# A change to a kernel

A Trainium2 kernel in Tile. Each change is traced through the code before it is run; then its result is given, and at the end why.

## The inputs

From the reference program:

~~~python
D_MODEL = 1024
BATCH = 1
SEQ = 512
DEPTH = 1
CTX_LEN = 256
GRID_W = 64
M_HEADS = 4
M_WIDTH = D_MODEL
M_HEAD_DIM = M_WIDTH // M_HEADS
CHUNK = 64
H_WIDTH = D_MODEL
HY_ORDER = 2
HY_EMB = 33
HY_BANDS = (HY_EMB - 1) // 2
HY_FILTER_WIDTH = 64
DECAY_TARGET = 1e-2
FAST_DECAY_PCT = 0.3
SLOW_DECAY_PCT = 1.5
SHORT_CONV = 3
D_FF = ((8 * D_MODEL + 3 * 256 - 1) // (3 * 256)) * 256
EPS = 1e-6
NEG = -1e30
K_OFF = 0
V_OFF = M_WIDTH
G_OFF = 2 * M_WIDTH
Q_OFF = G_OFF + 4 * M_HEADS
O_OFF = Q_OFF + M_WIDTH
HY_OFF = O_OFF + M_WIDTH
MG_OFF = HY_OFF + 3 * H_WIDTH
N_IN = MG_OFF + 2 * D_MODEL
R_O = O_OFF - Q_OFF
R_HY = HY_OFF - Q_OFF
R_GM = MG_OFF - Q_OFF
R_GH = R_GM + D_MODEL
kernel_name = "hybrid_mlstm_hyena_diffusion_block"
~~~

The reference program's inputs, by name, type and shape:

~~~text
x: float32 [1, 512, 1024]
c: float32 [1, 1024]
ctx: float32 [1, 256, 1024]
c_ctx: float32 [1024]
w_ada: float32 [1, 1024, 6144]
b_ada: float32 [1, 6144]
norm1_g: float32 [1, 1024]
w_in: float32 [1, 1024, 9232]
b_in: float32 [1, 9232]
kq_conv_w: float32 [1, 3, 2048]
kq_conv_b: float32 [1, 2048]
m_norm_g: float32 [1, 1024]
hy_conv_w: float32 [1, 3, 3072]
hy_conv_b: float32 [1, 3072]
hy_w1: float32 [1, 33, 64]
hy_b1: float32 [1, 64]
hy_w2: float32 [1, 64, 64]
hy_b2: float32 [1, 64]
hy_w3: float32 [1, 64, 64]
hy_b3: float32 [1, 64]
hy_w4: float32 [1, 64, 4096]
hy_freq: float32 [1, 64]
hy_decay: float32 [1, 2, 2, 1024]
hy_skip: float32 [1, 2, 1024]
w_pm: float32 [1, 1024, 1024]
w_ph: float32 [1, 1024, 1024]
w_out: float32 [1, 1024, 1024]
norm2_g: float32 [1, 1024]
ffn_w1: float32 [1, 1024, 2816]
ffn_w3: float32 [1, 1024, 2816]
ffn_w2: float32 [1, 2816, 1024]
final_g: float32 [1024]
~~~

## The kernel

This version passes the check below. Parts that the changes do not touch are left out, as marked.

~~~python
import math
from contextlib import contextmanager
import numpy as np
import concourse.bass as bass
import concourse.tile as tile
from concourse import mybir
F32 = mybir.dt.float32
F32R = mybir.dt.float32r
AF = mybir.ActivationFunctionType
ALU = mybir.AluOpType
PSUM = bass.MemoryType.PSUM
DRAM = bass.MemoryType.DRAM
D = 1024
SEQ = 512
CTX = 256
ROW = 64
NH = 4
DH = 256
DFF = 2816
KT = D // 128
FT = DFF // 128
EPS = 1e-6
NEG = -1e30
EMB = 33
SCRATCH = 8192
FW = 64
OFF_K, OFF_V, OFF_G, OFF_Q = 0, 1024, 2048, 2064
OFF_O = OFF_Q + D
OFF_H = OFF_O + D
OFF_GM = OFF_H + 3 * D
OFF_GH = OFF_GM + D
TWO_PI_HI = 6.28125
TWO_PI_LO = 2.0 * math.pi - 6.28125
MAGIC = 12582912.0
PI_IN = 3.1415925
VECS = [("cc", (KT, 2)), ("negt", (4,)), ("bin", (64,)), ("convw", (40, 3)), ("convb", (40,)), ("bada", (48, 2)),
# ... lines 37 to 72 left out
def lay_out(inp):
    a = {k: np.asarray(v) for k, v in inp.items()}
    c = shape_constants()
    def feat(x):
        t = x.shape[0]
        return x.T.reshape(KT, 128, t).transpose(1, 0, 2)
    def cols(v):
        return v.reshape(-1, 128).T
    def ftiles(w):
        k, f = w.shape
        return w.reshape(k // 128, 128, f // 128, 128).transpose(2, 1, 0, 3)
# ... lines 84 to 108 left out
    c["convb"] = cols(np.concatenate([kqb, hb]))
    def two(w):
        r, k = w.shape
        o = np.zeros((2, r, 2, k), np.float32)
        o[0, :, 0] = o[1, :, 1] = w
        return o.reshape(2 * r, 2 * k)
# ... lines 115 to 127 left out
    c["w1"] = ftiles(a["ffn_w1"][0])
    c["w3"] = ftiles(a["ffn_w3"][0])
    c["w2"] = ftiles(a["ffn_w2"][0])
    c["vecs"] = np.concatenate([c.pop(k).reshape(128, -1) for k, _ in VECS], 1)
    net = np.zeros((128, 256 + 128 + 128 + 256 + 4), np.float32)
    at = 0
# ... lines 134 to 140 left out
def build(nc, tc, I, out, dbg=None):
    from contextlib import ExitStack
    st = ExitStack()
    def pool(name, bufs=1, space=None, **kw):
        if space is not None:
            kw["space"] = space
        return tc.tile_pool(name=name, bufs=bufs, **kw)
    P0 = st.enter_context(pool("p0"))
    PW = st.enter_context(pool("pw"))
    psG = st.enter_context(pool("psg", 4, PSUM))
    psH = st.enter_context(pool("psh", 4, PSUM))
    PD = st.enter_context(pool("pd", 1, DRAM))
    act, dve, pe, gp = nc.scalar, nc.vector, nc.tensor, nc.gpsimd
    dma = nc.sync.dma_start
    store = nc.gpsimd.dma_start
    uid = [0]
    PR = [0]
    BUFS = {"hb": 6, "K": 2, "cx2": 2, "wr": 4, "dx": 6, "dy": 6, "st": 3, "s2": 6, "big": 16, "uh": 2, "ul": 2, "hTh": 8, "hTl": 8, "wa": 4}
    HOME = {}
    def T(p, shape, dt=F32, tag=None, bufs=None):
        uid[0] += 1
        p = HOME.get(tag, p)
        bufs = BUFS.get(tag, bufs)
        kw = {} if bufs is None else {"bufs": bufs}
        nm = f"{tag or 't'}_{uid[0]}"
        return p.tile(list(shape), dt, tag=tag or nm, name=nm, **kw)
    tails = []
    NQ, XA, AH, AQ, W0 = 4, (False, False), (2, 2), 2, (3, 0)
    def place(p, *tags):
        for tag, shape in tags:
            T(p, shape, F32, tag, 1)
    def bank(p=None):
        return T(p or psH, [128, 512], F32, "bank")
    def dump(name, ap):
        if dbg is not None and name in dbg:
            dma(dbg[name], ap)
    def load(p, key, shape, tag=None, src=None):
        t = T(p, shape, F32, tag or key)
        dma(t[:], I[key] if src is None else src)
        return t
    def split(hi, lo, x):
        act.activation(hi, x, AF.Copy)
        dve.tensor_sub(lo, x, hi.bitcast(F32))
    def store_halves(x, hi, dst):
        act.activation(hi.bitcast(F32R), x, AF.Copy)
        dve.tensor_sub(x.bitcast(F32R), x, hi)
        store(dst[0], hi)
        store(dst[1], x)
    def load_halves(hi, lo, src):
        gp.dma_start(hi, src[0].bitcast(F32R))
        gp.dma_start(lo, src[1].bitcast(F32R))
    def both(t, *at):
        return [t[(slice(None), i) + at] for i in range(2)]
    def mm3(o, wh, wl, xh, xl, first, last):
        pe.matmul(o, wh, xh, start=first, stop=False)
        pe.matmul(o, wh, xl, start=False, stop=False)
        return pe.matmul(o, wl, xh, start=False, stop=last)
    WMAX = 1088
    def wsplit(src, shape):
        n = int(np.prod(shape[1:]))
        raw = T(PW, [128, WMAX], F32, "wr")
        hi = T(PW, [128, WMAX], F32R, "wh", 4)
        lo = T(PW, [128, WMAX], F32R, "wl", 4)
        def view(t):
            v = t[:, :n]
            return v if len(shape) == 2 else v.rearrange("p (a b) -> p a b", a=shape[1])
        with tc.high_priority(PR[0]):
            if isinstance(src, list):
                for s, sl in src:
                    dma(view(raw)[:, :, sl], s)
            else:
                dma(view(raw), src)
            split(hi[:, :n], lo[:, :n], raw[:, :n])
        return view(hi), view(lo)
# ... lines 215 to 217 left out
    vec, at = {}, 0
# ... lines 219 to 224 left out
    n1g, n2g, fing, mng = (vec[k] for k in ("n1g", "n2g", "fing", "mng"))
# ... lines 226 to 233 left out
    modT = T(P0, [128, 6, KT, 2], F32, "modT")
    silc = None
    FT_K, FT_Q, FT_O, FT_H, FT_GM, FT_GH = 0, 8, 16, 24, 48, 56
    CV_K, CV_Q, CV_H = 0, 8, 16
# ... lines 238 to 253 left out
    raws = []
    def ada_slots(p, half):
        def rows(tag, n=2):
            return [T(p, [128, 512], F32, tag)[:] for _ in range(n)]
        slots = [rows("hTh"), rows("hTh"), rows("hTl"), rows("hTl")]
# ... lines 259 to 267 left out
        return slots
    def ada_load(p, half, slots):
        units = {}
        for kp in range(KT // 2):
            for a in range(2):
                if half == 0 and (kp, a) == W0:
                    dma(raws[0][:, :1024].rearrange("p (a b) -> p a b", a=KT), I["win"][FT_Q])
                u = slots.pop(0)
                for b in range(2):
                    dma(u[b], I["wada1"][half, kp, a, :, 2 * b : 2 * b + 2].rearrange("p a b -> p (a b)"))
                    for kk in range(2):
                        units[2 * kp + kk, 2 * a + b] = u[b][:, 256 * kk : 256 * kk + 256]
        return units
    def ada_first(p, half, units, tag):
        ps = bank()
        for k in range(KT):
# ... lines 284 to 304 left out
        def wada(j):
            w = T(PW, [128, WMAX], F32, "wr")[:, :D]
            dma(w, I["wada"][j])
            return w
# ... lines 309 to 320 left out
    def ada_row():
        th = T(PW, [128, WMAX], F32, "wr")[:, :D]
        dma(crow[:], I["crow"].broadcast_to([128, D]))
        act.activation(th, crow[:], AF.Tanh, scale=0.5)
        dve.tensor_scalar_mul(crow[:], crow[:], 0.5)
        dve.scalar_tensor_tensor(crow[:], th, 1.0, crow[:], op0=ALU.add, op1=ALU.mult)
    def rms_bcast(sums, nblk, pbank, p, tag):
        v = T(PW, [128, 8], F32, "rv", 2)
        for i, c in enumerate(sums if isinstance(sums, list) else [sums]):
            dve.tensor_scalar(v[:, i : i + c.shape[-1]], c, 1.0 / D, EPS, op0=ALU.mult, op1=ALU.add)
        r = T(PW, [128, 8], F32, "rr", 2)
        gp.tensor_tensor(r[:, :nblk], v[:, :nblk], negh[:, :nblk], op=ALU.pow)
        for b in range(nblk):
            pe.matmul(pbank[:, 128 * b : 128 * b + 128], r[:, b : b + 1].broadcast_to([128, 128]), ident, start=True, stop=True)
    def sq_sums(acc, x, k, nblk, p, tag, ps=None):
        n = 128 * nblk
        if k == 0:
            act.activation(acc[:, :n], x, AF.Square)
        else:
            sq = T(p, [128, 512], F32, tag)
            act.activation(sq[:, :n], x, AF.Square)
            dve.tensor_add(acc[:, :n], acc[:, :n], sq[:, :n])
        if k == KT - 1:
            for b in range(nblk):
                pe.matmul(ps[:, b : b + 1], acc[:, 128 * b : 128 * b + 128], ones[:, 0:1], start=True, stop=True)
    def filter_network(p, net):
        zT, w1, w2 = net[: 2 * EMB, :256], net[: 2 * EMB, 256:384], net[:, 384:512]
        w3, vec = net[:, 512:768].rearrange("p (a b) -> p a b", a=2), net[:, 768:772]
        F = T(p, [128, 4, SEQ], F32, "hb")
# ... lines 350 to 375 left out
    def spectrum_load(p, o, c):
        dec, skip = spectrum_vectors(p, o, c)
        act.activation(dec[:], dec[:], AF.Abs)
        return dec, skip, wsplit(I["hw4"][o, c].rearrange("p f n -> p (f n)"), [128, 512])
    def spectrum_vectors(p, o, c):
        dec = T(p, [128, 512], F32, "fd", 1)
        dma(dec[:], I["hdec"][o, c].rearrange("a f n -> a (f n)").broadcast_to([128, 512]))
        skip = T(p, [1, 256], F32, "fs", 1)
        dma(skip[:], I["hskip"][o, c])
        return dec, skip
    def filter_spectrum(p, pk, stack, negt, tabs, o, c, loaded):
# ... lines 387 to 402 left out
        sh = T(p, [128, 2, 4, 256], F32R, "hb")
        sl = T(p, [128, 2, 4, 256], F32R, "hb")
# ... lines 405 to 407 left out
        def acc(o_, terms):
            for i, (t, s, r) in enumerate(terms):
                mm3(o_, th[:, t], tl[:, t], sh[:, s, r], sl[:, s, r], i == 0, i == len(terms) - 1)
        def cosr(r):
            return 2 * r
        def nsin(r):
            return 2 * r + 1
# ... lines 415 to 425 left out
        flat = ee[:].rearrange("p e r n -> p e (r n)")
# ... lines 427 to 431 left out
        K = T(pk, [128, 2, 4, 256], F32, "K")
# ... lines 433 to 436 left out
    def long_conv(p, uh, ul, K, tabs, inv, mid, lag):
        th, tl = tabs
        ih, il = inv
        F = [None] * 4
        ee = T(p, [128, 4, 2, 256], F32, "hb")
        flat = ee[:].rearrange("p e r n -> p e (r n)")
        for a, b in ((0, 2), (1, 3)):
            F = []
# ... lines 445 to 453 left out
        X = T(p, [128, 2, 4, 256], F32, "hb")
# ... lines 455 to 466 left out
        Y = T(p, [128, 2, 4, 256], F32, "hb")
        dve.tensor_sub(Y[:, 0], t1[:, 0], t1[:, 1])
        dve.tensor_add(Y[:, 1], t2[:, 0], t2[:, 1])
        PM = T(p, [128, 2, 2, 2, 256], F32, "hb")
        dve.tensor_add(PM[:, 0], Y[:, :, 0:2], Y[:, :, 2:4])
        dve.tensor_sub(PM[:, 1], Y[:, :, 0:2], Y[:, :, 2:4])
        G = T(p, [128, 4, 2, 256], F32, "hb")
        P_, R_ = PM[:, 0, :, 0], PM[:, 0, :, 1]
        M_, S_ = PM[:, 1, :, 0], PM[:, 1, :, 1]
# ... lines 476 to 483 left out
        for r in range(4):
            split(Gh[:, r], Gl[:, r], G[:, r])
        mid()
        ys = []
        with behind(lag):
            for q in range(2):
                y = bank()
                for r in (2 * q, 2 * q + 1):
                    o_ = y[:, 256 * (r % 2) : 256 * (r % 2) + 256]
                    for i in range(2):
                        mm3(o_, ih[:, 2 * r + i], il[:, 2 * r + i], Gh[:, r, i], Gl[:, r, i], i == 0, i == 1)
                ys.append(y)
        return ys
    def gemm(ps, wh, wl, xh, xl, n, ks=range(KT)):
        for k in ks:
            m = mm3(ps[:, :n], wh[:, k], wl[:, k], xh[k][:, :n], xl[k][:, :n], k == 0, k == KT - 1)
        tails.append(m.ins)
    def behind(lag=0):
        return tc.issue_after(tails[-1 - lag])
    def conv3_late(p, b, n, row, cv, tag):
        cb = T(p, [128, 512], F32, tag)
        act.activation(cb[:, :n], b, AF.Identity, bias=convb[:, cv : cv + 1], scale=convw[:, cv, 1:2])
        taps3(cb, b, n, row, cv)
        return cb
    def taps3(cb, pb, n, row, cv):
        c3 = cb[:, :n].rearrange("p (r t) -> p r t", t=row)
        p3 = pb[:, :n].rearrange("p (r t) -> p r t", t=row)
        w0, w2 = convw[:, cv, 0:1], convw[:, cv, 2:3]
        dve.scalar_tensor_tensor(c3[:, :, 1:], p3[:, :, :-1], w0, c3[:, :, 1:], op0=ALU.mult, op1=ALU.add)
        dve.scalar_tensor_tensor(c3[:, :, :-1], p3[:, :, 1:], w2, c3[:, :, :-1], op0=ALU.mult, op1=ALU.add)
    def conv3(p, ps, n, row, ft, cv, tag, keep=None):
        with tc.high_priority(PR[0]):
            pb = T(p, [128, 512], F32, tag)
            cb = T(p, [128, 512], F32, keep or tag)
            act.activation(cb[:, :n], ps[:, :n], AF.Identity, bias=convm["b"][:, cv : cv + 1], scale=convw[:, cv, 1:2])
            act.activation(pb[:, :n], ps[:, :n], AF.Identity, bias=bin_[:, ft : ft + 1])
            taps3(cb, pb, n, row, cv)
        return cb
    def hy_tile(p, hT, which, i, tag, keep=None):
        ft = FT_H + 8 * which + i
        wh, wl = wsplit(I["win"][ft], [128, KT, 128])
        ps = bank(psG)
        gemm(ps, wh, wl, hT[0], hT[1], SEQ)
        return conv3(p, ps, SEQ, ROW, ft, CV_H + 8 * which + i, tag, keep)
    def to_tokens(cv):
        ps = bank()
        v = cv[:].rearrange("p (m r) -> p r m", r=4)
        for r in range(4):
            pe.transpose(ps[:, 128 * r : 128 * r + 128], v[:, r], ident)
        return ps[:].rearrange("p (r n) -> p r n", r=4)
    Kd = T(PD, [128, 2, 4, 2, 4, 256], F32, "Kd")
    hhd = T(PD, [128, 2, KT, SEQ], F32, "hhd")
    gmd = T(PD, [128, 2, KT, SEQ], F32, "gmd")
    kd = T(PD, [128, KT, SEQ + CTX], F32, "kd")
    qd = T(PD, [128, KT, SEQ], F32, "qd")
    od = T(PD, [128, KT, SEQ], F32, "od")
    vd = T(PD, [128, NH, 6, 256], F32, "vd")
    hmd = T(PD, [128, 2, KT, SEQ], F32, "hmd")
    y2d = T(PD, [128, KT, SEQ], F32, "y2d")
    gates = T(P0, [128, 6, 16], F32, "gates")
    bgb = T(P0, [128, 16], F32, "bgb")
    dma(bgb[:], I["bg"].broadcast_to([128, 16]))
    NV = 258
    def v_weights(h):
        w = 272 if h == 0 else 256
        parts = []
        for kh in range(2):
            src = [(I["wv"][h, kh], slice(0, 256))]
            if h == 0:
                src.append((I["wg"][kh], slice(256, 272)))
            parts.append(wsplit(src, [128, 4, w]))
        return parts
    def v_head(p, h, parts):
        w = 272 if h == 0 else 256
        bvb = T(p, [128, 256], F32, "s2")
        dma(bvb[:], I["bv"][:, 256 * h : 256 * h + 256].broadcast_to([128, 256]))
        per = 1 if h == 0 else 2
        for b0 in range(0, 6, per):
            ps = bank(psG)
            for j in range(per):
                b = b0 + j
                src, tb = (hT, b) if b < 4 else (hcT, b - 4)
                tk = slice(128 * tb, 128 * tb + 128)
                o = ps[:, 256 * j : 256 * j + w]
                for k in range(KT):
                    wh, wl = (z[:, k % 4] for z in parts[k // 4])
                    xh, xl = src[0][k][:, tk], src[1][k][:, tk]
                    pe.matmul(o, xh, wh, start=bool(k == 0), stop=False)
                    pe.matmul(o, xh, wl, start=False, stop=False)
                    m = pe.matmul(o, xl, wh, start=False, stop=bool(k == KT - 1))
            tails.append(m.ins)
            with tc.high_priority(PR[0]):
                vf = T(p, [128, 2, 256], F32, "s2")
                dve.tensor_tensor(
                    vf[:, :per], ps[:, : 256 * per].rearrange("p (a b) -> p a b", a=per),
                    bvb[:].rearrange("p (a b) -> p a b", a=1).broadcast_to([128, per, 256]), op=ALU.add,
                )
                store(vd[:, h, b0 : b0 + per], vf[:, :per])
            if h == 0:
                dve.tensor_add(gates[:, b0], ps[:, 256:272], bgb[:])
    def silu2(p, c, n, dst):
        with tc.high_priority(PR[0]):
            th = T(p, [128, 512], F32, "s2")
            act.activation(th[:, :n], c[:, :n], AF.Tanh, scale=0.5)
            dve.scalar_tensor_tensor(th[:, :n], th[:, :n], 1.0, c[:, :n], op0=ALU.add, op1=ALU.mult)
            store(dst, th[:, :n])
    def k_tile(p, ft):
        wh, wl = wsplit(I["win"][ft], [128, KT, 128])
        ps, pc = bank(psG), bank(psG)
        gemm(ps, wh, wl, hT[0], hT[1], SEQ)
        gemm(pc, wh, wl, hcT[0], hcT[1], CTX)
        c = conv3(p, ps, SEQ, ROW, ft, CV_K + ft, "s2")
        silu2(p, c, SEQ, kd[:, ft, :SEQ])
        c = conv3(p, pc, CTX, CTX, ft, CV_K + ft, "s2")
        silu2(p, c, CTX, kd[:, ft, SEQ:])
    def q_tile(p, i):
        wh, wl = wsplit(I["win"][FT_Q + i], [128, KT, 128])
        ps = bank(psG)
        gemm(ps, wh, wl, hT[0], hT[1], SEQ)
        c = conv3(p, ps, SEQ, ROW, FT_Q + i, CV_Q + i, "s2")
        silu2(p, c, SEQ, qd[:, i])
    def q_late(p, i):
        c = conv3_late(p, qb[i], SEQ, ROW, CV_Q + i, "s2")
        silu2(p, c, SEQ, qd[:, i])
    def gate_tile(p, ft, dst, tag="s2"):
        wh, wl = wsplit(I["win"][ft], [128, KT, 128])
        ps = bank(psG)
        gemm(ps, wh, wl, hT[0], hT[1], SEQ)
        with tc.high_priority(PR[0]):
            g = T(p, [128, SEQ], F32, tag)
            act.activation(g[:], ps[:], AF.Tanh, bias=bhalf[:, ft : ft + 1], scale=0.5)
            store(dst, g[:])
    G = {}
    def gate_math(p):
        pack = T(p, [128, 2048], F32, "hb")
        used = [0]
        def S(n, tag, dt=F32):
            if dt != F32 or tag in ("ad", "ao", "ax", "em"):
                return T(P0, [128] + n, dt, tag)
            m = int(np.prod(n))
            v = pack[:, used[0] : used[0] + m]
            used[0] += m
            if len(n) > 1:
                nm = "abcd"[: len(n)]
                v = v.rearrange(f"p ({' '.join(nm)}) -> p {' '.join(nm)}", **{q: w for q, w in zip(nm, n)})
            return v
# ... lines 630 to 650 left out
        ps = bank()
        L = ps[:, 0:48].rearrange("p (b d h) -> p b d h", b=6, d=2)
# ... lines 653 to 659 left out
        LF, B = lb[:, 0], lb[:, 1]
# ... lines 661 to 696 left out
        pf = bank()
# ... lines 698 to 706 left out
        R = S([14, 2, 4], "rt")
# ... lines 708 to 740 left out
    def target_rows():
        rr = T(PM_, [128, 512], F32R, "rrow")
        gp.memset(rr[:].bitcast(F32), 0.0)
        for q, (g0, n) in enumerate(((0, 4), (4, 4), (8, 3), (11, 3))):
            pr = bank()
            for j in range(n):
                pe.transpose(pr[:16, 128 * j : 128 * j + 128], G["rhl"][:, g0 + j].bitcast(F32), ident)
            act.activation(rr[32 * q : 32 * q + 16, : 128 * n], pr[:16, : 128 * n], AF.Copy)
        G["rr"] = rr
    PIECE = (
# ... lines 751 to 753 left out
    def parts(dt=F32):
        return T(PM_, [128, 10, 128], dt, "dy"), T(PM_, [128, 8, 128], dt, "dx")
    def piece(w, d, s):
        t0, n, i, off = PIECE[d][s]
        return w[i][:, off : off + n]
    def decay(h, d):
        w = parts()
        rr = G["rr"]
        def rows(q, n, masked=False):
            ps = bank()
            s_ = sel[:, 8 * q + 4 * d + h : 8 * q + 4 * d + h + 1].broadcast_to([128, 128])
            pe.matmul(ps[:, :n], s_, rr[:, :n], start=True, stop=not masked)
            if masked:
                pe.matmul(ps[:, :n], identr[:], mask[:, d : d + 1].broadcast_to([128, 4, 128]), start=False, stop=True)
            return ps
        def put(s, b0, n, ps, c0, bias):
            act.activation(
                piece(w, d, s)[:, b0 : b0 + n], ps[:, c0 : c0 + 128 * n].rearrange("p (a b) -> p a b", a=n), AF.Exp, bias=bias
            )
# ... lines 773 to 781 left out
        for s, ps, c0 in ((o[0], p1, 0), (o[1], p2, 0), (o[2], p2, 256)):
            put(s, 1 if d == 0 else 0, PIECE[d][s][1] - 1, ps, c0, G["ao"][:, d, s, h : h + 1])
        return w
    def staged(src, n, hi, lo, a=None):
        t = T(PW, [128, WMAX], F32, "wr")[:, :n]
        if a:
            t = t.rearrange("p (a b) -> p a b", a=a)
        dma(t, src)
        split(hi, lo, t)
    def load_head(h):
        kh, kl = (T(PT, [128, 2048], F32R, "K")[:, :1536].rearrange("p (a b) -> p a b", a=2) for _ in range(2))
        qh, ql = T(PT, [128, 2, SEQ], F32R, "uh"), T(PT, [128, 2, SEQ], F32R, "ul")
        staged(qd[:, 2 * h : 2 * h + 2], 2 * SEQ, qh[:], ql[:], 2)
        if h == 0:
            fill(next(cf))
        for i in range(2):
            staged(kd[:, 2 * h + i], SEQ + CTX, kh[:, i], kl[:, i])
        return (qh, ql), (kh, kl)
    weighed, valued = [], []
    def load_values(h):
        Vh, Vl = T(PM_, [128, 6, NV], F32R, "vh"), T(PM_, [128, 6, NV], F32R, "vl")
        gp.memset(Vh[:, :, 256:257].bitcast(F32), 1.0)
        gp.memset(Vh[:, :, 257:258].bitcast(F32), 0.0)
        gp.memset(Vl[:, :, 256:258].bitcast(F32), 0.0)
        n0 = len(nc.cur_bb.bb.instructions)
        for b, n in ((0, 4), (4, 2)):
            staged(vd[:, h, b : b + n], 256 * n, Vh[:, b : b + n, :256], Vl[:, b : b + n, :256], n)
        valued[:] = last_of(nc.cur_bb.bb.instructions[n0:])
        return Vh, Vl
    def last_of(traced):
        ends = {i.engine: i for i in traced if i.engine in (nc.vector.engine, nc.scalar.engine)}
        return list(ends.values())
    @contextmanager
    def issued_behind(ends):
        with ExitStack() as stack:
            for i in ends:
                stack.enter_context(tc.issue_after(i))
            yield
# ... lines 820 to 832 left out
    def halves(Dm):
        wh, wl = parts(F32R), parts(F32R)
        for i in (1, 0):
            split(wh[i][:], wl[i][:], Dm[i][:])
        return wh, wl
    def values(h, d, W, V, den, hs):
        (wh, wl), (Vh, Vl) = W, V
# ... lines 840 to 855 left out
    def head_norm(hs):
        for t in range(4):
            stt = T(PM_, [128, 6], F32, "bst", 2)
            mv = T(PM_, [128, 2], F32, "mv", 2)
            rs = T(PM_, [128, 1], F32, "rs", 2)
            dve.bn_stats(out=stt[:], in_=hs[:, t])
            dve.bn_aggr(out=mv[:], in_=stt[:])
            dve.tensor_scalar_add(rs[:], mv[:, 1:2], EPS)
            gp.tensor_tensor(rs[:], rs[:], negh[:, :1], op=ALU.pow)
            dve.tensor_scalar(hs[:, t], hs[:, t], mv[:, 0:1], rs[:], op0=ALU.subtract, op1=ALU.mult)
    def head_gate(h):
        o = [T(PM_, [128, SEQ], F32, "s2") for _ in range(2)]
        for i in range(2):
            dma(o[i][:], od[:, 2 * h + i])
        return o
    def head_out(h, hs, o, keep=False):
        kept = []
        pt = [bank(), bank()]
        for t in range(4):
            for i in range(2):
                pe.transpose(pt[i][:, 128 * t : 128 * t + 128], hs[:, t, 128 * i : 128 * i + 128], ident)
        for i in range(2):
            hg = T(PM_, [128, 512], F32, "s2")
            act.activation(hg[:], pt[i][:], AF.Copy, scale=mngh[:, 2 * h + i : 2 * h + i + 1])
            dve.scalar_tensor_tensor(hg[:], o[i][:], 1.0, hg[:], op0=ALU.add, op1=ALU.mult)
            if keep:
                kept.append(hg)
            else:
                store_halves(hg[:], o[i][:], both(hmd, 2 * h + i))
        return kept
    P1 = ExitStack()
    PT = st.enter_context(pool("pt"))
    HOME.update({t: PT for t in ("hTh", "hTl", "K", "uh", "ul", "s2")})
    amod = T(P0, [128, KT, 2], F32, "amod")
    PH = P1.enter_context(pool("ph"))
# ... lines 891 to 896 left out
    fl = T(PH, [128, 10, 128], F32R, "dfl", 1)
    def tables(key, hi, lo, n):
        for j in range(0, n, 8):
            m = min(8, n - j)
            raw = T(PW, [128, WMAX], F32, "wr")
            v = raw[:, : 128 * m].rearrange("p (a b) -> p a b", a=m)
            dma(v, I[key][:, j : j + m])
            split(hi[:, j : j + m], lo[:, j : j + m], v)
    def spectrum(o, c, loaded=None):
        return filter_spectrum(PH, PH, stack, negt, (fh, fl), o, c, loaded or spectrum_load(PH, o, c))
    xt, cxt = [], []
# ... lines 908 to 922 left out
    slots = [ada_slots(PH, i) for i in range(2)]
    units = [ada_load(PH, 0, slots[0])]
    ada = ada_first(PH, 0, units[0], "s2")
    def ahead(n):
        for _ in range(n):
            m = next(ada)
        return m
# ... lines 930 to 939 left out
    early = []
    def early_split(i):
        raw, *hl = [
            v[:, :1024].rearrange("p (a b) -> p a b", a=KT) for v in (raws[i], T(PW, [128, WMAX], F32R, "wh", 4), T(PW, [128, WMAX], F32R, "wl", 4))
        ]
        first = act.activation(hl[0], raw, AF.Copy).ins
        early.append(hl)
        yield first
        dve.tensor_sub(hl[1], raw, hl[0].bitcast(F32))
# ... lines 949 to 963 left out
    hT = ([], [])
    def modulate(x, hi, lo, k, i, on_act):
        a_, b_ = amod[:, k, i : i + 1], modT[:, 0, k, i : i + 1]
        high = act.activation(hi, x, AF.Identity, bias=b_, scale=a_).ins
        t = x if on_act else T(PH, [128, 512], F32, "s2")[:, : x.shape[-1]]
        if on_act:
            act.activation(t, x, AF.Identity, bias=b_, scale=a_)
        else:
            dve.tensor_scalar(t, x, a_, b_, op0=ALU.mult, op1=ALU.add)
        return high, dve.tensor_sub(lo, t, hi.bitcast(F32)).ins
    def modulated(p):
        for k in range(4 * p, 4 * p + 4):
            for i, t in enumerate(("hTh", "hTl")):
                hT[i].append(T(PT, [128, SEQ], F32R, t))
            low = modulate(xt[k], hT[0][k][:], hT[1][k][:], k, 0, XA[p])
        return low
    def part(i, p):
        gemm(qps[i], *early[i], *hT, SEQ, range(4 * p, 4 * p + 4))
        if p:
            act.activation(qb[i], qps[i][:], AF.Identity, bias=bin_[:, FT_Q + i : FT_Q + i + 1])
# ... lines 984 to 1029 left out
    def fetch(o, c):
        K = T(PH, [128, 2, 4, 256], F32, "K")
        dma(K[:], Kd[:, o, c])
        return K
    later = ada_later(0, 3 * KT)
    def background():
        next(later, None)
    open_spectrum = []
    def next_spectrum(between=None):
        if open_spectrum:
            with behind():
                list(open_spectrum.pop())
        if between:
            between(PH)
        if sp:
            open_spectrum.append(spectrum(*sp.pop(0)))
            next(open_spectrum[0])
            next(open_spectrum[0])
# ... lines 1048 to 1061 left out
    CF = (1, 1, 0, 1, 1, 1, 1)
# ... lines 1063 to 1065 left out
        fills.append(lambda i=i: gate_tile(PH, FT_O + i, od[:, i]))
# ... lines 1067 to 1069 left out
    def fill(n):
        for _ in range(n):
            if fills:
                fills.pop(0)()
# ... lines 1074 to 1076 left out
        def finish(which, i, cv):
            sl = slice(128 * i, 128 * i + 128)
            with behind():
                tk = to_tokens(cv)
            if which == 0:
                split(u[0][:, :, sl], u[1][:, :, sl], tk)
            else:
                act.activation(g1[:, :, sl], tk, AF.Copy)
# ... lines 1085 to 1087 left out
                cv = hy_tile(PH, hT, which, 2 * c + i, "s2")
# ... lines 1089 to 1098 left out
        def mid0():
            fill(BF[c][0])
            x2.extend(hy_tile(PH, hT, 2, 2 * c + i, "s2", "cx2") for i in range(2))
        def mid1():
            ahead.append(signal(c + 1) if c < 3 else None)
            fill(BF[c][1])
# ... lines 1105 to 1131 left out
    PMS = ExitStack()
    PM_ = PMS.enter_context(pool("pm", reuse_waits="tile"))
    place(PM_, ("rrow", [128, 512]), ("mask", [128, 256]), ("identr", [128, 128]), ("sel", [128, 32]), ("selr", [128, 32]),
          ("dy", [128, 1280]), ("dx", [128, 1024]))
    def reload(src, hi, lo, ks=range(KT)):
        xs = ([], [])
        for k in ks:
            xs[0].append(hi())
            xs[1].append(lo())
            load_halves(xs[0][-1][:], xs[1][-1][:], both(src, k))
        return xs
    def scr():
        return T(PT, [128, SEQ], F32, "s2")
    def slots(tag, dt=F32R):
        return lambda: T(PT, [128, SEQ], dt, tag)
    def ph_tiles():
        hh = reload(hhd, slots("hTh"), slots("hTl"))
        for d in range(KT):
            wh, wl = wsplit(I["wph"][d], [128, KT, 128])
            g = scr()
            dma(g[:], gmd[:, 1, d])
            ps = bank(psG)
            gemm(ps, wh, wl, hh[0], hh[1], SEQ)
            dve.scalar_tensor_tensor(g[:], g[:], 1.0, ps[:], op0=ALU.add, op1=ALU.mult)
            store(y2d[:, d], g[:])
            yield
    fill(next(cf))
    L = load_head(0)
    fill(next(cf))
    V = load_values(0)
    sel = T(PM_, [128, 32], F32R, "sel")
    selr = load(PM_, "sel", [128, 32], "selr")
    act.activation(sel[:], selr[:], AF.Copy)
    mask = T(PM_, [128, 2, 128], F32R, "mask")
    maskr = load(PM_, "mask", [128, 2, 128], "s2")
    act.activation(mask[:], maskr[:], AF.Copy)
    identr = T(PM_, [128, 128], F32R, "identr")
    act.activation(identr[:], ident, AF.Copy)
    target_rows()
    def steps(n):
        for _ in range(n):
            background()
    Dm = [decay(0, d) for d in range(2)]
    fill(next(cf))
    weigh(0, L[0], L[1], Dm)
    fill(next(cf))
    W = [halves(Dm[d]) for d in range(2)]
    fill(next(cf))
    ada_row()
    steps(2)
    ph = ph_tiles()
    ST = (0, 0, 0, 0)
    PHN = ((0, 1), (1, 1), (1, 1), (0, 0))
    done = []
    def beside(h, i):
        for _ in range(PHN[h][i]):
            with issued_behind(valued if i == 0 else ()):
                next(ph)
        steps(ST[h])
    def late(keep=False):
        if done:
            with behind():
                ends.extend(head_out(*done.pop(), keep))
    ends = []
    for h in range(NH):
# ... lines 1197 to 1199 left out
        if last:
            sp_ = [T(PT, [128, 2048], F32R, "K") for _ in range(2)]
            parts_ = [[v[:, 512 * j : 512 * j + 512] for j in range(4)] for v in sp_]
            for i, tag in enumerate(("uh", "ul")):
                v = T(PT, [128, 2, SEQ], F32R, tag)
                parts_[i] += [v[:, 0], v[:, 1]]
            its = [iter(v) for v in parts_]
            hm = reload(hmd, lambda: next(its[0]), lambda: next(its[1]), range(4))
        else:
            with issued_behind(weighed):
                L = load_head(h + 1)
# ... lines 1211 to 1217 left out
                fill(len(fills))
            beside(h, 0)
            late()
            weigh(h + 1, L[0], L[1], Dm)
        values(h, 1, W[1], V, den, hs)
        if last:
            late(True)
        else:
            V = load_values(h + 1)
            W = [halves(Dm[d]) for d in range(2)]
            beside(h, 1)
        with tc.high_priority(PR[0] if last else 0):
            head_norm(hs)
        done.append((h, hs, head_gate(h)))
    for t in ends:
        for i in range(2):
            hm[i].append(next(its[i]))
        split(hm[0][-1], hm[1][-1], t[:])
    next(ph)
    next(ph)
    with behind():
        ends = head_out(*done.pop(), True)
    PMS.close()
    PF = st.enter_context(pool("pf", reuse_waits="tile"))
    BUFS["big"] = 36
    g1h = T(P0, [128, KT], F32, "g1h")
    g2h = T(P0, [128, KT], F32, "g2h")
    am2 = T(P0, [128, KT], F32, "am2")
    def big(dt=F32R):
        return T(PF, [128, SEQ], dt, "big")
    def half(t, hf):
        return t[:, 256 * hf : 256 * hf + 256]
    for t in ends:
        hi, lo = big(), big()
        split(hi[:], lo[:], t[:])
        hm[0].append(hi)
        hm[1].append(lo)
    for _ in ph:
        pass
    def staged_gemms(key, xs, n, last, finish, total, each=1):
        opened = []
        for d in range(total):
            wh, wl = wsplit(I[key][d], [128, KT, 128])
            ps = bank(psG)
            if d < n:
                gemm(ps, wh, wl, *xs, SEQ, range(last))
                opened.append((ps, wh, wl))
                if d < n - 1:
                    continue
                for j, (ps, wh, wl) in enumerate(opened):
                    with behind():
                        gemm(ps, wh, wl, *xs, SEQ, range(last, KT))
                    finish(j, ps)
            else:
                gemm(ps, wh, wl, *xs, SEQ)
                finish(d, ps)
    y = ([], [])
    def merge(d, ps):
        g = scr()
        dma(g[:], gmd[:, 0, d])
        t = scr()
        dma(t[:], y2d[:, d])
        dve.scalar_tensor_tensor(g[:], g[:], 1.0, ps[:], op0=ALU.add, op1=ALU.mult)
        dve.tensor_add(g[:], g[:], t[:])
        y[0].append(big())
        y[1].append(big())
        split(y[0][-1][:], y[1][-1][:], g[:])
        steps(2)
    staged_gemms("wpm", hm, 3, 6, merge, KT)
    dve.tensor_scalar_mul(g1h[:], modT[:, 2, :, 0], 0.5)
    def out_tile(ps, n, d, g, c0, x, xo, acc):
        sl = slice(c0, c0 + n)
        dve.scalar_tensor_tensor(xo[:, sl], ps[:, :n], g[:, d : d + 1], x[:, sl], op0=ALU.mult, op1=ALU.add)
        sq = acc if d == 0 else scr()
        act.activation(sq[:, sl], xo[:, sl], AF.Square)
        if 0 < d < KT - 1:
            dve.tensor_add(acc[:, sl], acc[:, sl], sq[:, sl])
        return sq
    def half_sums(acc, sq, hf):
        cols = []
        for b in range(2):
            sl = slice(256 * hf + 128 * b, 256 * hf + 128 * b + 128)
            s_ = bank()[:, 0:1]
            pe.matmul(s_, acc[:, sl], ones[:, 0:1], start=True, stop=False)
            pe.matmul(s_, sq[:, sl], ones[:, 0:1], start=False, stop=True)
            cols.append(s_)
        return cols
    def half_rms(cols):
        rb = bank()
        rms_bcast(cols, 2, rb, PF, "s2")
        return rb
    xq = [T(PT, [128, 4, SEQ], F32, "K") for _ in range(2)]
    x1, xr = [v[:, i] for v in xq for i in range(4)], []
    acc1 = scr()
    LAST = 4
    for d in range(KT):
        xr.append(scr() if d < KT - LAST else big(F32))
        dma(xr[-1][:], I["xT"][:, d])
    def project(d, ps):
        out_tile(ps, SEQ, d, g1h, 0, xr[d], x1[d], acc1)
        steps(2)
    staged_gemms("wout", y, 2, KT - 1, project, KT - LAST)
    dve.scalar_tensor_tensor(am2[:], modT[:, 4, :, 0], 1.0, n2g, op0=ALU.add, op1=ALU.mult)
    ws = [wsplit(I["wout"][d], [128, KT, 128]) for d in range(KT - LAST, KT)]
    h2 = ([slots("hTh")() for _ in range(KT)], [slots("hTl")() for _ in range(KT)])
    def last_tile(hf, d):
        wh, wl = ws[d - KT + LAST]
        ps = bank(psG)
        gemm(ps, wh, wl, [half(t, hf) for t in y[0]], [half(t, hf) for t in y[1]], 256)
        return out_tile(ps, 256, d, g1h, 256 * hf, xr[d], x1[d], acc1)
    def norm2(hf, cols):
        with behind():
            rb = half_rms(cols)
        ts = []
        for k in range(KT):
            if k % 2 == 0:
                pair = scr()
            ts.append(half(pair, k % 2))
            m = dve.scalar_tensor_tensor(ts[k], half(x1[k], hf), am2[:, k : k + 1], rb[:, :256], op0=ALU.mult, op1=ALU.mult)
            act.activation(half(h2[0][k], hf), ts[k], AF.Identity, bias=modT[:, 3, k, 0:1])
        with tc.issue_after(m.ins):
            for k in range(KT):
                hi = half(h2[0][k], hf).bitcast(F32)
                dve.scalar_tensor_tensor(half(h2[1][k], hf), ts[k], modT[:, 3, k, 0:1], hi, op0=ALU.add, op1=ALU.subtract)
    for d in range(KT - LAST, KT):
        sq = last_tile(0, d)
    sq1 = last_tile(1, KT - LAST)
    with behind():
        cols = half_sums(acc1, sq, 0)
    sq1 = last_tile(1, KT - LAST + 1)
    norm2(0, cols)
    for d in range(KT - LAST + 2, KT):
        sq1 = last_tile(1, d)
    def high_first(ps, wh, wl, hf):
        n = 0
        for w, x in ((wh, 0), (wl, 0), (wh, 1)):
            for k in range(KT):
                n += 1
                m = pe.matmul(ps, w[:, k], half(h2[x][k], hf), start=n == 1, stop=n == 3 * KT)
        tails.append(m.ins)
    ff = ([], [])
    lead = {}
    jobs = [("w1", 0), ("w3", 0), ("w1", 1), ("w3", 1)]
    wlead = [wsplit(I[n][f], [128, KT, 128]) for n, f in jobs]
    for hf in range(2):
        for (n, f), (wh, wl) in zip(jobs, wlead):
            if hf == 0:
                if len(lead) == 1:
                    with behind():
                        cols = half_sums(acc1, sq1, 1)
                if len(lead) == 2:
                    norm2(1, cols)
                lead[n, f] = bank(psG)
            high_first(half(lead[n, f], hf), wh, wl, hf)
    later = ada_later(3 * KT, 4 * KT)
    def up(n, f):
        if (n, f) in lead:
            return lead[n, f]
        wh, wl = wsplit(I[n][f], [128, KT, 128])
        ps = bank(psG)
        gemm(ps, wh, wl, h2[0], h2[1], SEQ)
        return ps
    for f in range(FT):
        pa = up("w1", f)
        pb = up("w3", f)
        t = scr()
        act.activation(t[:], pa[:], AF.Tanh, scale=0.5)
        dve.scalar_tensor_tensor(t[:], t[:], 1.0, pa[:], op0=ALU.add, op1=ALU.mult)
        dve.tensor_tensor(t[:], t[:], pb[:], op=ALU.mult)
        if f < 4:
            pair = T(PT, [128, 2, SEQ], F32R, ("uh", "ul")[f % 2])
            hl = pair[:, 0], pair[:, 1]
        else:
            hl = big(), big()
        for i in range(2):
            ff[i].append(hl[i])
        split(hl[0][:], hl[1][:], t[:])
        background()
    dve.tensor_scalar_mul(g2h[:], modT[:, 5, :, 0], 0.5)
    acc2 = scr()
    def last_norm(hf, sq):
        rb = half_rms(half_sums(acc2, sq, hf))
        r2 = rb[:, :256].rearrange("p (a n) -> p a n", a=1).broadcast_to([128, 2, 256])
        for d in range(0, KT, 2):
            t = scr()[:].rearrange("p (a n) -> p a n", a=2)
            dve.tensor_tensor(t, xq[d // 4][:, d % 4 : d % 4 + 2, 256 * hf : 256 * hf + 256], r2, op=ALU.mult)
            dma(half2(out, d, hf), t)
    def half2(o, d, hf):
        return o[:, d : d + 2, 256 * hf : 256 * hf + 256]
    for d in range(KT):
        ws = []
        for k0 in (0, 8, 16):
            n = min(8, FT - k0)
            wh, wl = wsplit(I["w2"][d, :, k0 : k0 + n], [128, n, 128])
            ws += [(wh[:, k], wl[:, k]) for k in range(n)]
        for c0, n in ((0, SEQ),) if d < KT - 1 else ((0, 256), (256, 256)):
            ps = bank(psG)
            sl = slice(c0, c0 + n)
            for k in range(FT):
                mm3(ps[:, :n], ws[k][0], ws[k][1], ff[0][k][:, sl], ff[1][k][:, sl], k == 0, k == FT - 1)
            sq = out_tile(ps, n, d, g2h, c0, x1[d], x1[d], acc2)
            act.activation(x1[d][:, sl], x1[d][:, sl], AF.Copy, scale=fing[:, d : d + 1])
            if n < SEQ:
                last_norm(c0 // 256, sq)
    st.close()
def kernel(**inputs):
    import concourse.bacc as bacc
    from concourse.bass_utils import run_bass_kernel_spmd
    nc = bacc.Bacc("TRN2", target_bir_lowering=False, num_devices=1, dynamic_dma_scratch_size=SCRATCH)
    arrays = lay_out(inputs)
    aps = {k: nc.dram_tensor(f"in_{k}", v.shape, F32, kind="ExternalInput").ap() for k, v in arrays.items()}
    o = nc.dram_tensor("out_y", (128, KT, SEQ), F32, kind="ExternalOutput").ap()
    with tile.TileContext(nc) as tc:
        build(nc, tc, aps, o)
    r = run_bass_kernel_spmd(nc, [{f"in_{k}": v for k, v in arrays.items()}], core_ids=[0])
    y = r.results[0]["out_y"]
    return np.ascontiguousarray(y.transpose(2, 1, 0).reshape(1, SEQ, D))
~~~

## The check

Each version is built for the chip and then run in the instruction-level simulator with its race detector on. The run must end, and the outputs must be finite and agree with the reference within bounds. A version can fail by a data race, a semaphore race, a deadlock, NaN or inf, wrong values, a read of memory that it has not written, or a refusal by the build. The simulator fills memory that was never written with NaN and refuses most reads of bytes that still belong to an earlier tile. Tile gives a tile its slot at its first write; tiles of one tag take their slots in the order in which the code first writes them, while other ready work may be reordered; a deadlock over slots is found when the kernel is built.

## Change 1, to the kernel above

~~~diff
--- before.py
+++ after.py
@@ -540,6 +540,7 @@
     vd = T(PD, [128, NH, 6, 256], F32, "vd")
     hmd = T(PD, [128, 2, KT, SEQ], F32, "hmd")
     y2d = T(PD, [128, KT, SEQ], F32, "y2d")
+    x1d = T(PD, [128, KT, SEQ], F32, "x1d")
     gates = T(P0, [128, 6, 16], F32, "gates")
     bgb = T(P0, [128, 16], F32, "bgb")
     dma(bgb[:], I["bg"].broadcast_to([128, 16]))
@@ -1239,7 +1240,7 @@
         ends = head_out(*done.pop(), True)
     PMS.close()
     PF = st.enter_context(pool("pf", reuse_waits="tile"))
-    BUFS["big"] = 36
+    BUFS["big"] = 34
     g1h = T(P0, [128, KT], F32, "g1h")
     g2h = T(P0, [128, KT], F32, "g2h")
     am2 = T(P0, [128, KT], F32, "am2")
@@ -1315,6 +1316,7 @@
         dma(xr[-1][:], I["xT"][:, d])
     def project(d, ps):
         out_tile(ps, SEQ, d, g1h, 0, xr[d], x1[d], acc1)
+        store(x1d[:, d], x1[d])
         steps(2)
     staged_gemms("wout", y, 2, KT - 1, project, KT - LAST)
     dve.scalar_tensor_tensor(am2[:], modT[:, 4, :, 0], 1.0, n2g, op0=ALU.add, op1=ALU.mult)
@@ -1325,14 +1327,12 @@
         ps = bank(psG)
         gemm(ps, wh, wl, [half(t, hf) for t in y[0]], [half(t, hf) for t in y[1]], 256)
         return out_tile(ps, 256, d, g1h, 256 * hf, xr[d], x1[d], acc1)
+    scaled = [big(F32) for _ in range(KT)]
     def norm2(hf, cols):
         with behind():
             rb = half_rms(cols)
-        ts = []
+        ts = [half(t, hf) for t in scaled]
         for k in range(KT):
-            if k % 2 == 0:
-                pair = scr()
-            ts.append(half(pair, k % 2))
             m = dve.scalar_tensor_tensor(ts[k], half(x1[k], hf), am2[:, k : k + 1], rb[:, :256], op0=ALU.mult, op1=ALU.mult)
             act.activation(half(h2[0][k], hf), ts[k], AF.Identity, bias=modT[:, 3, k, 0:1])
         with tc.issue_after(m.ins):
@@ -1348,6 +1348,7 @@
     norm2(0, cols)
     for d in range(KT - LAST + 2, KT):
         sq1 = last_tile(1, d)
+    store(x1d[:, KT - LAST :], xq[1][:])
     def high_first(ps, wh, wl, hf):
         n = 0
         for w, x in ((wh, 0), (wl, 0), (wh, 1)):
@@ -1355,7 +1356,7 @@
                 n += 1
                 m = pe.matmul(ps, w[:, k], half(h2[x][k], hf), start=n == 1, stop=n == 3 * KT)
         tails.append(m.ins)
-    ff = ([], [])
+    ff, raw = ([None] * FT, [None] * FT), []
     lead = {}
     jobs = [("w1", 0), ("w3", 0), ("w1", 1), ("w3", 1)]
     wlead = [wsplit(I[n][f], [128, KT, 128]) for n, f in jobs]
@@ -1377,22 +1378,113 @@
         ps = bank(psG)
         gemm(ps, wh, wl, h2[0], h2[1], SEQ)
         return ps
-    for f in range(FT):
+    def silu_half(a):
+        t = scr()
+        act.activation(t[:], a, AF.Tanh, scale=0.5)
+        dve.scalar_tensor_tensor(t[:], t[:], 1.0, a, op0=ALU.add, op1=ALU.mult)
+        return t
+    def gated(t, b):
+        raw.append(big(F32))
+        dve.tensor_tensor(raw[-1][:], t[:], b, op=ALU.mult)
+    def ff_split(k, hi, lo):
+        split(hi, lo, raw[k][:])
+        ff[0][k], ff[1][k] = hi, lo
+    KH, ring = KT // 2, [0]
+    def input_sums():
+        sh = modT[:, 3, :, 0]
+        dsh = T(PF, [128, KH], F32, "dsh", 1)
+        dve.tensor_sub(dsh[:], sh[:, KH:], sh[:, :KH])
+        for k in range(KH):
+            (l0, l1), (h0, h1) = ([half(scaled[j], i) for i in range(2)] for j in (k, k + KH))
+            dve.tensor_sub(l0, l1, l0)
+            dve.scalar_tensor_tensor(l1, h1, dsh[:, k : k + 1], l1, op0=ALU.add, op1=ALU.subtract)
+            dve.scalar_tensor_tensor(h1, h1, sh[:, k + KH : k + KH + 1], l0, op0=ALU.add, op1=ALU.subtract)
+            dve.scalar_tensor_tensor(h0, h0, sh[:, k + KH : k + KH + 1], h1, op0=ALU.add, op1=ALU.subtract)
+        pairs = [[T(PT, [128, 2, SEQ], F32R, t) for _ in range(2)] for t in ("uh", "ul")]
+        hl = [[t[:, j] for t in p for j in range(2)] for p in pairs]
+        for k in range(KT):
+            if k == KH:
+                for x in hl:
+                    x[:0] = [big()[:] for _ in range(KH)]
+            k_ = (k + KH) % KT
+            hi, lo = (x[k % KH] for x in hl)
+            split(hi, lo, scaled[k_][:])
+        return [[[x[k + k0][:, 256 * c : 256 * c + 256] for k in range(KH)] for x in hl] for k0, c in ((0, 0), (KH, 1), (0, 1), (KH, 0))]
+    def weight_sums(n, f):
+        H = KH * 128
+        r1, r2 = (T(PW, [128, WMAX], F32, "wr") for _ in range(2))
+        dma(r1[:, : 2 * H], I[n][f].rearrange("p a b -> p (a b)"))
+        dma(r2[:, : 2 * H], I[n][f + 1].rearrange("p a b -> p (a b)"))
+        a11, a12, a21, a22 = r1[:, :H], r1[:, H : 2 * H], r2[:, :H], r2[:, H : 2 * H]
+        def pair():
+            ring[0] += 1
+            if ring[0] % 5 == 0:
+                return T(PF, [128, 2 * H], F32R, "xh", 1), T(PF, [128, 2 * H], F32R, "xl", 1)
+            return T(PW, [128, WMAX], F32R, "wh", 4), T(PW, [128, WMAX], F32R, "wl", 4)
+        p, q, u, v = pair(), pair(), pair(), pair()
+        split(p[0][:, : 2 * H], p[1][:, : 2 * H], r1[:, : 2 * H])
+        split(q[0][:, :H], q[1][:, :H], a22)
+        gp.tensor_tensor(a11, a11, a21, op=ALU.subtract)
+        gp.tensor_tensor(a21, a21, a22, op=ALU.add)
+        gp.tensor_tensor(a22, a22, a11, op=ALU.subtract)
+        gp.tensor_tensor(a12, a12, a22, op=ALU.subtract)
+        split(u[0][:, : 2 * H], u[1][:, : 2 * H], r1[:, : 2 * H])
+        split(v[0][:, : 2 * H], v[1][:, : 2 * H], r2[:, : 2 * H])
+        def blocks(w, i):
+            return [[t[:, H * i + 128 * k : H * i + 128 * k + 128] for k in range(KH)] for t in w]
+        return dict(a11=blocks(p, 0), a12=blocks(p, 1), a22=blocks(q, 0), s3=blocks(u, 0), s4=blocks(u, 1), s1=blocks(v, 0), s2=blocks(v, 1))
+    def pair_up(n, f, ts, p):
+        w = weight_sums(n, f)
+        b11, b21, b22 = ([[half(t, hf) for t in x[k0 : k0 + KH]] for x in h2] for k0, hf in ((0, 0), (KH, 0), (KH, 1)))
+        b = [bank(p) for _ in range(4)]
+        for a, x, o in (("a11", b11, half(b[0], 0)), ("a12", b21, half(b[1], 0)), ("a22", ts[3], half(b[2], 0)), ("s3", ts[2], half(b[3], 0)),
+                        ("s4", b22, half(b[3], 1)), ("s1", ts[0], half(b[2], 1)), ("s2", ts[1], half(b[1], 1))):
+            for k in range(KH):
+                m = mm3(o, w[a][0][k], w[a][1][k], x[0][k], x[1][k], k == 0, k == KH - 1)
+        tails.append(m.ins)
+        c = T(PT, [128, 2048], F32, "K")[:, :1792].rearrange("p (a n) -> p a n", a=7)
+        def two(t):
+            return t[:].rearrange("p (a n) -> p a n", a=2)
+        def twice(i):
+            return c[:, i : i + 1].broadcast_to([128, 2, 256])
+        act.activation(c[:, 6], half(b[0], 0), AF.Copy)
+        dve.tensor_tensor(c[:, 0:5:4], two(b[1]), twice(6), op=ALU.add)
+        dve.tensor_tensor(c[:, 5:7], two(b[3]), twice(4), op=ALU.add)
+        dve.tensor_tensor(c[:, 2:4], two(b[2]), twice(5), op=ALU.add)
+        dve.tensor_tensor(c[:, 1], half(b[2], 1), c[:, 6], op=ALU.add)
+        flat = c.rearrange("p a n -> p (a n)")
+        return flat[:, :512], flat[:, 512:1024]
+    LEAD, EARLY = 4, 2
+    for f in range(LEAD):
         pa = up("w1", f)
         pb = up("w3", f)
-        t = scr()
-        act.activation(t[:], pa[:], AF.Tanh, scale=0.5)
-        dve.scalar_tensor_tensor(t[:], t[:], 1.0, pa[:], op0=ALU.add, op1=ALU.mult)
-        dve.tensor_tensor(t[:], t[:], pb[:], op=ALU.mult)
-        if f < 4:
-            pair = T(PT, [128, 2, SEQ], F32R, ("uh", "ul")[f % 2])
-            hl = pair[:, 0], pair[:, 1]
-        else:
-            hl = big(), big()
+        gated(silu_half(pa[:]), pb[:])
+        if f == 1:
+            ts = input_sums()
+    background()
+    early = 0
+    for f in range(LEAD, FT, 2):
+        t = [silu_half(a) for a in pair_up("w1", f, ts, psH)]
+        b = pair_up("w3", f, ts, psG)
         for i in range(2):
-            ff[i].append(hl[i])
-        split(hl[0][:], hl[1][:], t[:])
+            gated(t[i], b[i])
+        if early < EARLY and f > LEAD:
+            for _ in range(1):
+                ff_split(early, big()[:], big()[:])
+                early += 1
         background()
+    def places():
+        for _ in range(KT):
+            yield slots("hTh")()[:], slots("hTl")()[:]
+        for _ in range(FT - EARLY - KT - 4):
+            yield big()[:], big()[:]
+        for _ in range(2):
+            u, v = (T(PT, [128, 2, SEQ], F32R, t) for t in ("uh", "ul"))
+            for j in range(2):
+                yield u[:, j], v[:, j]
+    free = places()
+    x1.clear()
+    xq = [T(PT, [128, 4, SEQ], F32, "K") for _ in range(2)]
     dve.tensor_scalar_mul(g2h[:], modT[:, 5, :, 0], 0.5)
     acc2 = scr()
     def last_norm(hf, sq):
@@ -1404,19 +1496,39 @@
             dma(half2(out, d, hf), t)
     def half2(o, d, hf):
         return o[:, d : d + 2, 256 * hf : 256 * hf + 256]
-    for d in range(KT):
-        ws = []
-        for k0 in (0, 8, 16):
-            n = min(8, FT - k0)
-            wh, wl = wsplit(I["w2"][d, :, k0 : k0 + n], [128, n, 128])
-            ws += [(wh[:, k], wl[:, k]) for k in range(n)]
+    def w2_part(d, k0):
+        n = min(8, FT - k0)
+        wh, wl = wsplit(I["w2"][d, :, k0 : k0 + n], [128, n, 128])
+        return [(wh[:, k], wl[:, k]) for k in range(n)]
+    def reload_x1(i):
+        store(xq[i][:], x1d[:, 4 * i : 4 * i + 4])
+        x1.extend(xq[i][:, j] for j in range(4))
+    pair = [bank() for _ in range(2)]
+    for k0 in (0, 8, 16):
+        ws = [w2_part(d, k0) for d in range(2)]
+        for k in range(k0, min(k0 + 8, FT)):
+            if ff[0][k] is None:
+                ff_split(k, *next(free))
+            for d in range(2):
+                m = mm3(pair[d][:], *ws[d][k - k0], ff[0][k][:], ff[1][k][:], k == 0, k == FT - 1)
+        if k0 < 16:
+            reload_x1(k0 // 8)
+    tails.append(m.ins)
+    def down_tile(d, ps, c0, n):
+        sl = slice(c0, c0 + n)
+        sq = out_tile(ps, n, d, g2h, c0, x1[d], x1[d], acc2)
+        act.activation(x1[d][:, sl], x1[d][:, sl], AF.Copy, scale=fing[:, d : d + 1])
+        return sq
+    for d in range(2):
+        down_tile(d, pair[d], 0, SEQ)
+    for d in range(2, KT):
+        ws = [w for k0 in (0, 8, 16) for w in w2_part(d, k0)]
         for c0, n in ((0, SEQ),) if d < KT - 1 else ((0, 256), (256, 256)):
             ps = bank(psG)
             sl = slice(c0, c0 + n)
             for k in range(FT):
                 mm3(ps[:, :n], ws[k][0], ws[k][1], ff[0][k][:, sl], ff[1][k][:, sl], k == 0, k == FT - 1)
-            sq = out_tile(ps, n, d, g2h, c0, x1[d], x1[d], acc2)
-            act.activation(x1[d][:, sl], x1[d][:, sl], AF.Copy, scale=fing[:, d : d + 1])
+            sq = down_tile(d, ps, c0, n)
             if n < SEQ:
                 last_norm(c0 // 256, sq)
     st.close()
~~~

### Trace

**Step 1. The hunks in order.**
- DRAM tile `x1d` [128, 8, 512] in `PD`.
- `BUFS["big"]` goes from 36 to 34 slots of 2 KiB in `PF`.
- `project` stores `x1[d]` to `x1d[:, d]`.
- `scaled`: eight `big(F32)` tiles replace the `s2` pairs in `norm2`.
- `store(x1d[:, 4:], xq[1][:])` follows the last `last_tile`.
- `ff` becomes indexed, and `raw` holds unsplit products.
- New: `input_sums`, `weight_sums` (tags `xh`, `xl`, `wh`, `wl`, `wr`), and `pair_up` (four banks, tag `K`).
- The FFN loop is 4 plain tiles, then 9 pairs. `background()` runs 10 times instead of 22.
- `places`, reuse of tag `K` for a second `xq`, reload from `x1d`, and a joint down pass for d = 0, 1 in two `psH` banks.

**Step 2. Is the input algebra right?** Take B11 and B12 as k 0..3, columns 0 and 1, and B21 and B22 as k 4..7. `scaled` lacks the shift `sh`. `l0 = l1 - l0` gives T1 = B12 − B11, where the shift cancels. `l1 = (h1 + dsh) - l1`, with `dsh = sh[:, KH:] - sh[:, :KH]`, gives T3 = B22 − B12. `h1 = h1 + sh - l0` gives T2 = B22 − T1. `h0 = h0 + sh - h1` gives B21 − T2. The return tuples (0,0), (4,1), (0,1), (4,0) select T1, T2, T3 and B21 − T2 as `ts[0..3]`.

**Step 3. Does the list surgery keep the k order?** For k = 0..3, `k_` = 4..7 goes into the `uh`/`ul` views 0..3. At k = 4, `x[:0] =` inserts four `big` views in front. Then k = 4..7 has `k_` = 0..3 and `x[k % 4]` = the new front. So entries 0..3 hold `scaled[0..3]` and 4..7 hold `scaled[4..7]`, as the return indexes them.

**Step 4. Weight sums.** `a11 - a21` = S3. `a21 + a22` = S1. `a22 - a11` = A22 − A11 + A21 = S2. `a12 - a22` = S4. `p` and `q` are split from the originals earlier in the code, and Tile orders the later in-place writes behind those reads. `u` comes from `r1` = [S3, S4], `v` from `r2` = [S1, S2], and the dictionary names agree. The GpSimd operands are SBUF and elementwise per partition, so no core reads another core's output.

**Step 5. Recombination.** Banks: b0 = P1. b1 = (P2 = A12·B21, P6 = S2·T2). b2 = (−P4 = A22·(B21−T2), P5 = S1·T1). b3 = (P7 = S3·T3, P3 = S4·B22). `c[6]` = P1. `c[0:5:4]` gives c0 = P1+P2 and c4 = P1+P6. `c[5:7]` gives c5 = c4+P7 and c6 = c4+P3. `c[2:4]` gives c2 = c5−P4 and c3 = c5+P5. c1 = P5+c6. These are C11, C12, C21 and C22 in the order of `flat[:, :512]` and `flat[:, 512:1024]`. Each DVE addition has one PSUM input and one SBUF input, which the Trainium skill's PSUM page allows.

**Step 6. Can two groups in one bank damage each other?** That page says a starting matmul clears the bits of the whole bank, not its data. In b1, b2 and b3 the first half ends at `k == KH - 1` before the second half starts. No group is open when the bits clear, and the finished data stay.

**Step 7. PSUM slots.** The w1 call takes all four `psH` banks and the w3 call all four `psG` banks. Does `background()` hold a `psH` bank between calls? `ada_later` is partly left out; the visible `wada` and `ada_row` use SBUF rows and a broadcast row, and no bank is shown. On printed lines each bank is freed by the `c` operations.

**Step 8. Number of `background` calls.** One call follows the lead loop, and f = 4, 6, ..., 20 adds nine, so 10 for the eight tiles `3*KT..4*KT` behind `modT[:, 5]`. The earlier 24 tiles have at least 2 + 16 + 8 = 26 calls, the same excess of two. The generator's body is partly left out, so the count is consistent but not proved.

**Step 9. `big` slots.** In `norm2`: 4 (hm) + 16 (y) + 4 (xr) + 8 (scaled) = 32. At `input_sums`: 8 scaled, 2 raw, 8 new. At the end of the pairs: `raw` 22 − 2 early + 4 early halves + 8 of `ts` = 32, within 34. In the down pass, k = 2..9 go to `hTh`/`hTl`. At k = 10, 12 raw + 4 + 2 = 18. At the last `big` pair, 20 halves plus at most 5 raw = 25. No wait on a later instruction arises.

**Step 10. `places` count.** 8 + (22 − 2 − 8 − 4 = 8) + 4 = 20, and k = 2..21 makes 20 calls. The `uh` and `ul` slots wait for `ts` readers, and `hTh` for `h2` readers. The last of these are matmuls before the down pass in PE order.

**Step 11. Weight rings.** Calls use pairs 1–4, then 5–8. Pair 5 takes `xh`/`xl`, and 6–8 take the oldest `wh`/`wl`. Each call needs at most four pairs out of 4 + 1, and never two from `xh`: multiples of five are five apart. The waited matmuls belong to earlier calls. `wr` takes two of four. If `ada_later` held two rows ahead, two would remain for `r1` and `r2`.

**Step 12. `K` slots and x1.** The first `c` tiles need old `xq[0]` and `xq[1]`. Their readers are the `norm2` passes and the stores, all earlier. Rows 0..3 of `x1d` are written in `project`, rows 4..7 after both halves of d = 4..7. `reload_x1(0)` and `(1)` run after k0 = 0 and 8, and fill `x1` with eight views before `down_tile(0, ...)`. Tile tracks the DRAM tile and waits for the stores. The two DMAs on one queue would not be ordered by the queue alone, as the skill's DMA page states, so this wait is needed and Tile emits it. `last_norm` reads the rebound `xq`.

**Step 13. `s2` slots.** `t[0]` and `t[1]` stay across the w3 call, two of six. `acc2` first writes at d = 0, when they are free.

**Step 14. Space.** `PF`: 34·2048 + 2·4096 + `dsh` = 77,824 + about 32 bytes, against 73,728 before, so +4 KiB. `PT`: 16+16+16+8+8+12 = 76 KiB = 77,824. `PW`: 12·4352 = 52,224 plus 128 for `rv` and `rr`. The sum is about 208,032. With the 8 KiB scratch, 229,376 − 8,192 = 221,184 remains, leaving about 13,150 bytes for `P0` and `crow`. The tiles named in the print are small (`modT` 384, `gates` 384, the vectors and `crow` a few KiB). The full total cannot be formed, but no overflow shows.

**Step 15. Down pass.** Two `psH` banks accumulate over k = 0..21, each with one start and one stop. `ws[d][k - k0]` uses two of four ring pairs. `ff[0][k]` is filled before use, with k = 0, 1 already set at f = 6, 8.

**Step 16. Weighing.** The algebra, slot counts and reload close on printed lines. The riskiest new access is the read of `x1d` into reused `K` slots, closed by the two stores that cover all eight rows and by Tile's tracking. Residual doubt sits in the space for `P0` and in the ten `background` calls. The forecast is a pass.

Verdict before the run: it passes the check (chance of passing: 77 in 100).

### Result

The version passed the check. It also gave the right result on a Trainium2 chip.

## Why change 1 passed

A near version deadlocked:

~~~text
DeadlockException: Deadlock detected!
Tile big_1854_11085 (needed by I-11210, InstActivation from kernel.py::1390) is waiting for a slot of tag 'big' of pool 'pf' (bufs=34); all of that tag's slots are held by big_1492_8639, big_1494_8644, big_1517_8757, big_1527_8824, big_1561_9070, big_1562_9072, big_1596_9319, big_1597_9321, big_1598_9323, big_1599_9326, big_1633_9574, big_1634_9576, big_1635_9578, big_1636_9581, big_1670_9829, big_1671_9831, big_1705_10078, big_1706_10080, big_1740_10327, big_1741_10329, big_1775_10576, big_1776_10578, big_1810_10825, big_1811_10827, big_1844_11073, big_1845_11075, big_1846_11077, big_1847_110 [cut]
[cut]
~~~

From that version to this one:

~~~diff
--- before.py
+++ after.py
@@ -1385,10 +1385,9 @@
         return t
     def gated(t, b):
-        raw.append(big())
-        dve.tensor_tensor(raw[-1][:].bitcast(F32), t[:], b, op=ALU.mult)
-    def ff_split(k, hi):
-        act.activation(hi, raw[k][:].bitcast(F32), AF.Copy)
-        dve.tensor_sub(raw[k][:], raw[k][:].bitcast(F32), hi.bitcast(F32))
-        ff[0][k], ff[1][k] = hi, raw[k]
+        raw.append(big(F32))
+        dve.tensor_tensor(raw[-1][:], t[:], b, op=ALU.mult)
+    def ff_split(k, hi, lo):
+        split(hi, lo, raw[k][:])
+        ff[0][k], ff[1][k] = hi, lo
     KH, ring = KT // 2, [0]
     def input_sums():
@@ -1456,5 +1455,5 @@
         flat = c.rearrange("p a n -> p (a n)")
         return flat[:, :512], flat[:, 512:1024]
-    LEAD, EARLY = 4, 4
+    LEAD, EARLY = 4, 2
     for f in range(LEAD):
         pa = up("w1", f)
@@ -1471,10 +1470,18 @@
             gated(t[i], b[i])
         if early < EARLY and f > LEAD:
-            for _ in range(2):
-                ff_split(early, big()[:])
+            for _ in range(1):
+                ff_split(early, big()[:], big()[:])
                 early += 1
         background()
-    free = [big()[:] for _ in range(FT - 8 - EARLY)]
-    free += [t[:, j] for t in [T(PT, [128, 2, SEQ], F32R, g) for g in ("uh", "ul", "uh", "ul")] for j in range(2)]
+    def places():
+        for _ in range(KT):
+            yield slots("hTh")()[:], slots("hTl")()[:]
+        for _ in range(FT - EARLY - KT - 4):
+            yield big()[:], big()[:]
+        for _ in range(2):
+            u, v = (T(PT, [128, 2, SEQ], F32R, t) for t in ("uh", "ul"))
+            for j in range(2):
+                yield u[:, j], v[:, j]
+    free = places()
     x1.clear()
     xq = [T(PT, [128, 4, SEQ], F32, "K") for _ in range(2)]
@@ -1502,5 +1509,5 @@
         for k in range(k0, min(k0 + 8, FT)):
             if ff[0][k] is None:
-                ff_split(k, free.pop(0))
+                ff_split(k, *next(free))
             for d in range(2):
                 m = mm3(pair[d][:], *ws[d][k - k0], ff[0][k][:], ff[1][k][:], k == 0, k == FT - 1)
~~~

The easiest place to break was tag `big` in the down pass. Every `ff` half is read until the last down tile, so it keeps its slot until then.

In the near version `ff[0][k], ff[1][k] = hi, raw[k]` kept all 22 `raw` tiles as low halves. With 4 early high halves that is 26 of 34 slots. `free` then asked for FT − 8 − EARLY = 10 more, 36 in all. Eight fit. The ninth, at k = 12, waits for a slot that only later down matmuls can release, and those need that same half.

The message agrees: 26 holders are printed up to `big_1845_11075`, then `big_1846_11077` and onward. Counting names from `big_1846`, `big_1854` is the ninth. It is needed by an `InstActivation` at line 1390, which by the hunk header is the `act.activation` in `ff_split`.

Here `split(hi, lo, raw[k][:])` makes each `raw` tile die at its split, and `places` sends k = 2..9 to `hTh`/`hTl`. That leaves 12 `raw` tiles and 4 early halves. The eight `big` pairs then peak at 20 halves + 5 raw = 25. The earlier peak, with the eight `ts` tiles, is 20 + 4 + 8 = 32. The deciding rule, that a slot stays held until its tile's readers are done, comes from the code's tags and the message.

The trace in hindsight. The forecast was right. Step 9 decided it, with step 10; its counts of 32 at the end of the pairs, and 18 and 25 in the down pass, recount correctly. Its 32 for `norm2` is too high: the `hm` tiles have their last readers in the `wpm` gemms, before `norm2`, so at most 28 are live there. The error is on the safe side.

Step 12 is false in "Their readers are the `norm2` passes and the stores": the `Square` activation in `out_tile` also reads `xo`, which is `x1[d]`. It too is earlier, so the conclusion stands.

Steps 7 and 8 rested on the partly left-out `ada_later`, and step 11's two rows held ahead was a supposition. Step 14 could not form the total for `P0`. The result settles these doubts for this version: no bank or slot deadlock, space suffices, and ten `background` calls give values within the check. The chip's right result is a separate run that agrees.

To carry over. When a change keeps unsplit tiles and splits them later, count that tag's slots at the first split of the consuming pass and at the last. Ask whether each source tile dies at its split or lives on as an operand until the final reader.
